# A change to a kernel

A Trainium2 kernel in raw Bass. Each change is traced through the code before it is run; then its result is given, and at the end why.

## The inputs

From the reference program:

~~~python
D_MODEL = 1024
BATCH = 1
SEQ = 1024
DEPTH = 1
DEC_BATCH = 8
DEC_SEQ = 4
PAST_LEN = 4096
PAGE_SIZE = 128
M_HEADS = 4
M_HEAD_DIM = D_MODEL // M_HEADS
M_WIDTH = M_HEADS * M_HEAD_DIM
M_CHUNK = 128
A_HEADS = 16
A_KV_HEADS = 4
A_GROUP = A_HEADS // A_KV_HEADS
A_HEAD_DIM = D_MODEL // A_HEADS
A_Q_WIDTH = A_HEADS * A_HEAD_DIM
A_KV_WIDTH = A_KV_HEADS * A_HEAD_DIM
WINDOW = 128
ROPE_DIM = A_HEAD_DIM // 4
ROPE_THETA = 500000.0
N_GROUPS = 4
EXPERTS_PER_GROUP = 8
N_EXPERTS = N_GROUPS * EXPERTS_PER_GROUP
TOP_K = 2
EXPERT_FF = D_MODEL // 4
MOE_BLOCK = 128
EPS = 1e-6
SPLITS = (M_WIDTH, M_WIDTH, M_WIDTH, M_WIDTH, 2 * M_HEADS, A_Q_WIDTH, A_KV_WIDTH, A_KV_WIDTH, D_MODEL, D_MODEL)
IN_WIDTH = sum(SPLITS)
kernel_name = 'hybrid_mlstm_swa_hmoe_step'
_drawn_inputs = setup_inputs
def setup_inputs(seed: int = 0) -> dict:
    key = jax.random.key(seed)
    ks = jax.random.split(key, 32)
    f32 = jnp.float32
    nrm = lambda k, shape, scale: jax.random.normal(k, shape, f32) * scale
    cache_rows = min(WINDOW, PAST_LEN)
    b_if = jnp.concatenate([
        nrm(ks[8], (DEPTH, M_HEADS), 0.1),
        jnp.broadcast_to(jnp.linspace(3.0, 6.0, M_HEADS, dtype=f32), (DEPTH, M_HEADS)) + nrm(ks[9], (DEPTH, M_HEADS), 0.1),
    ], axis=-1)
    return {
        'x_prompt': nrm(ks[0], (BATCH, SEQ, D_MODEL), 1.0),
        'x_sample': nrm(ks[1], (DEC_BATCH, DEC_SEQ, D_MODEL), 1.0),
        'state_C': nrm(ks[2], (DEPTH, DEC_BATCH, M_HEADS, M_HEAD_DIM, M_HEAD_DIM), 0.05),
        'state_n': nrm(ks[3], (DEPTH, DEC_BATCH, M_HEADS, M_HEAD_DIM), 0.05),
        'state_m': nrm(ks[4], (DEPTH, DEC_BATCH, M_HEADS), 1.0),
        'cache_k': nrm(ks[5], (DEPTH, DEC_BATCH, cache_rows, A_KV_HEADS, A_HEAD_DIM), 1.0),
        'cache_v': nrm(ks[6], (DEPTH, DEC_BATCH, cache_rows, A_KV_HEADS, A_HEAD_DIM), 1.0),
        'w_in': nrm(ks[7], (DEPTH, D_MODEL, IN_WIDTH), D_MODEL ** -0.5),
        'b_if': b_if,
        'norm_mix': 1.0 + nrm(ks[10], (DEPTH, D_MODEL), 0.05),
        'mlstm_norm': 1.0 + nrm(ks[11], (DEPTH, M_WIDTH), 0.05),
        'attn_sinks': nrm(ks[12], (DEPTH, A_HEADS), 0.5),
        'w_proj_a': nrm(ks[13], (DEPTH, M_WIDTH, D_MODEL), M_WIDTH ** -0.5),
        'w_proj_b': nrm(ks[14], (DEPTH, A_Q_WIDTH, D_MODEL), A_Q_WIDTH ** -0.5),
        'w_out': nrm(ks[15], (DEPTH, D_MODEL, D_MODEL), D_MODEL ** -0.5),
        'norm_ffn': 1.0 + nrm(ks[16], (DEPTH, D_MODEL), 0.05),
        'w_group': nrm(ks[17], (DEPTH, D_MODEL, N_GROUPS), D_MODEL ** -0.5),
        'b_group': nrm(ks[18], (DEPTH, N_GROUPS), 0.01),
        'w_router': nrm(ks[19], (DEPTH, D_MODEL, N_EXPERTS), D_MODEL ** -0.5),
        'b_router': nrm(ks[20], (DEPTH, N_EXPERTS), 0.01),
        'w_gate_e': nrm(ks[21], (DEPTH, N_EXPERTS, D_MODEL, EXPERT_FF), D_MODEL ** -0.5),
        'w_up_e': nrm(ks[22], (DEPTH, N_EXPERTS, D_MODEL, EXPERT_FF), D_MODEL ** -0.5),
        'w_down_e': nrm(ks[23], (DEPTH, N_EXPERTS, EXPERT_FF, D_MODEL), EXPERT_FF ** -0.5),
        'norm_final': 1.0 + nrm(ks[24], (D_MODEL,), 0.05),
    }
def setup_inputs(seed=0):
    import zlib
    import numpy as np
    out = dict(_drawn_inputs(seed))
    spreads = {}
    factors = {'attn_sinks': 7.528, 'b_group': 3.593, 'b_router': 3.135}
    for name, (base, spread) in spreads.items():
        noise = np.random.default_rng([zlib.crc32(name.encode()), seed]).standard_normal(out[name].shape)
        drawn = base * np.exp(spread * noise) if base else spread * noise
        out[name] = jnp.asarray(drawn.astype(out[name].dtype))
    for name, factor in factors.items():
        out[name] = (out[name] * factor).astype(out[name].dtype)
    return out
~~~

## The kernel

This version passes the check below. Parts that the changes do not touch are left out, as marked.

~~~python
from contextlib import ExitStack
import numpy as np
import concourse.bass as bass
from concourse import mybir
F32 = mybir.dt.float32
F32R = mybir.dt.float32r
BF16 = mybir.dt.bfloat16
I32 = mybir.dt.int32
U32 = mybir.dt.uint32
ALU = mybir.AluOpType
ACT = mybir.ActivationFunctionType
AX = mybir.AxisListType
D = 1024
KT = D // 128
TP = 1024
NPT = TP // 128
NB, DS = 8, 4
TS = NB * DS
T = TP + TS
NT = NPT + 1
NC = 352
NG = T // NC
MH, MD = 4, 256
AH, AG, AD = 16, 4, 64
WIN = 128
NX = 4
NGRP, EPG, NE, FF = 4, 8, 32, 256
CW = 256
CHUNK = KT * CW
NOVER = (2 * T) // 128
NBLK = NE + NOVER
# ... lines 32 to 47 left out
def rows(t):
    return 128 if t < NPT else TS
def build(nc, x_prompt, x_sample, state_C, state_n, state_m, cache_k, cache_v, w_in, b_if, norm_mix,
# ... lines 51 to 59 left out
    x2_d = nc.dram_tensor("x2_scratch", (T, D), F32, kind="Internal").ap()
# ... lines 61 to 63 left out
    yp = y_prompt[0]
    ys_out = y_sample.rearrange("b t d -> (b t) d")
# ... lines 66 to 73 left out
    with ctx:
        def sem(name):
            return ctx.enter_context(nc.semaphore(name))
        def alloc(stack, name, shape, dt=F32):
            return stack.enter_context(nc.sbuf_tensor(name, shape, dt))
# ... lines 79 to 90 left out
        def C(name, p=128):
            o, w = OFF[name]
            return cst[0:p, o:o + w]
        s1 = ExitStack()
        with s1:
# ... lines 96 to 139 left out
            with sc_:
                nd = alloc(sc_, "nd", [128, NT, MD + 1])
# ... lines 142 to 182 left out
        with s3:
            a3 = lambda n, s, dt=F32: alloc(s3, n, s, dt)
# ... lines 185 to 190 stand in the diff
                mixT = b3("mixT", [128, KT, T])
                sgt = [b3(f"sgt{i}", [128, T]) for i in range(2)]
                tmp3 = b3("tmp3", [128, NC])
        s4 = ExitStack()
        with s4:
            a4 = lambda n, s, dt=F32: alloc(s4, n, s, dt)
            idx = a4("idx", [128, 2, NBLK], I32)
            slot = a4("slot", [128, 2, NT], I32)
            wgt = a4("wgt", [128, 2, NT])
            ovt = a4("ovt", [1, 2, NOVER], I32)
            s4a = ExitStack()
            with s4a:
                b4 = lambda n, s, dt=F32: alloc(s4a, n, s, dt)
                x2 = b4("x2", [128, NT, D])
                s4n = ExitStack()
                with s4n:
# ... lines 207 to 214 stand in the diff
                LE = b4("LE", [128, NT, NE])
                m8 = b4("m8", [128, NT, 8])
                i8 = b4("i8", [128, NT, 8], U32)
                v8 = b4("v8", [128, NT, 8])
                j8 = b4("j8", [128, NT, 8], U32)
# ... lines 220 to 225 stand in the diff
                R = b4("R", [128, NT + 1, NE])
                RO = b4("RO", [128, 2, NT, NE])
# ... lines 228 to 234 stand in the diff
                ovf = b4("ovf", [1, 2, NOVER])
# ... lines 236 to 242 stand in the diff
                stg = stage + [c4(f"stg{i}", [128, CHUNK]) for i in range(4)]
                xg = [c4(f"xg{i}", [128, D]) for i in range(2)]
                xh = [c4(f"xh{i}", [128, KT, 128], F32R) for i in range(2)]
                xl = [c4(f"xl{i}", [128, KT, 128], F32R) for i in range(2)]
                ixs = [c4(f"ixs{i}", [128, 1], I32) for i in range(2)]
                dxs = [c4(f"dxs{i}", [128, 1], I32) for i in range(2)]
                sg_ = c4("sg_", [128, FF])
                hh = c4("hh", [128, FF])
# ... lines 251 to 263 stand in the diff
        WL = [w[:, :] for w in wlo] + [fl[:, i * CHUNK:(i + 1) * CHUNK] for i in range(4)]
        pb = [ctx.enter_context(nc.psum_tensor(f"pb{i}", [128, 512], F32)) for i in range(4)]
        pw = ctx.enter_context(nc.psum_tensor("pw", [128, 2, 512], F32))
        pq = ctx.enter_context(nc.psum_tensor("pq", [128, 2, 512], F32))
# ... lines 268 to 275 left out
        ld_x = [sem(f"ld_x{i}") for i in range(NX)]
# ... lines 277 to 346 left out
        ld_n = sem("ld_n")
# ... lines 348 to 350 left out
        f_tr = sem("f_tr")
# ... lines 352 to 354 left out
        q_sg = sem("q_sg")
        q_mm = sem("q_mm")
        q_ev = sem("q_ev")
        mx_hi = sem("mx_hi")
        mx_lo = sem("mx_lo")
        ld_x2 = sem("ld_xs")
# ... lines 361 to 367 left out
        st_h = [sem(f"st_h{i}") for i in range(2)]
        n_tr = sem("n_tr")
        n_tc = sem("n_tc")
        n_lg = sem("n_lg")
        n_lc = sem("n_lc")
        init_r = sem("init_r")
        r_v = sem("r_v")
# ... lines 375 to 382 stand in the diff
        e_xh = sem("e_xh")
        e_xl = sem("e_xl")
# ... lines 385 to 395 left out
        f_o = sem("f_o")
        st_f = [sem(f"st_f{i}") for i in range(NX)]
# ... lines 398 to 418 left out
        def tok(t):
            return slice(t * 128, t * 128 + rows(t))
# ... lines 421 to 440 left out
        def _(sp):
# ... lines 442 to 448 left out
            for t in range(NT):
                if t >= NX:
                    sp.wait_ge(x_n, t - NX + 1)
                sp.dma_start(xt[t % NX][0:rows(t), :], xrows(t)).then_inc(ld_x[t % NX], 16)
                if t == 0:
                    sp.dma_start(gB[:, :], norm_mix.to_broadcast([128, D])).then_inc(ld_c, 16)
# ... lines 455 to 491 left out
            def qkv(dst, src, sem_):
# ... lines 493 to 496 left out
                sp.dma_start(dst[:, ZK:ZO], src[:, ZK:ZO]).then_inc(sem_, 16)
            for i in range(4):
                for b in range(2):
                    sp.wait_ge(X_tr, BL(i, b - 2))
                    qkv(X[b], zt_d[tok(2 * i + b), :], ld_X[b])
                    if i == 1 and b == 0:
# ... lines 503 to 507 left out
                        for cache, dst in ((cache_k, kc), (cache_v, vc)):
                            sp.dma_start(dst[:, :, :], cache[0].rearrange("b w g d -> w b (g d)")).then_inc(ld_b, 16)
# ... lines 510 to 524 left out
            sp.dma_start(tng[:, :], mlstm_norm.to_broadcast([128, D])).then_inc(ld_n, 16)
            for n in range(2 * NT):
# ... lines 527 to 529 left out
                if n >= NX:
                    sp.wait_ge(f_tr, n - NX + 1)
                sp.dma_start(tin[n % NX][0:rows(t), :], (hm_d, o_d)[p][tok(t), :]).then_inc(ld_t[n % NX], 16)
# ... lines 533 to 535 left out
                if t == NT - 1:
                    for k in range(KT):
                        r = KT * p + k
                        if r >= 2:
                            sp.wait_ge(q_ev, 3 * (r - 1))
                        sp.dma_start(sgt[r % 2][:, :], zg_d[r * 128:(r + 1) * 128, :]).then_inc(ld_q[r % 2], 16)
# ... lines 542 to 550 stand in the diff
                sp.dma_start(wr[:, :, 0:NGRP], w_group[0].rearrange("(k p) n -> p k n", p=128)).then_inc(ld_r, 16)
                sp.dma_start(wr[:, :, NGRP:NGRP + NE], w_router[0].rearrange("(k p) n -> p k n", p=128)).then_inc(ld_r, 16)
# ... lines 553 to 558 left out
            for t in range(NT):
                sp.wait_ge(o_ev, 3 * NT + t + 1)
                sp.dma_start(x2_d[tok(t), :], x2[0:rows(t), t, :]).then_inc(st_x, 16)
            def expert_weights(e, par, n, back, ms=range(3)):
                for m in ms:
# ... lines 564 to 567 left out
                    sp.dma_start(stg[s][:, :].rearrange("p (k n) -> p k n", k=KT if m < 2 else 2), src
                                 ).then_inc(ld_w[s], 16)
            sp.wait_ge(r_v, R_END)
            sp.wait_ge(st_x, 16 * NT)
            for i in range(2):
# ... lines 573 to 582 stand in the diff
                    used_ = sp.value_load(ovt[0:1, 0, bass.ds(j, 1)], min_val=0, max_val=1)
                    e_ = sp.value_load(ovt[0:1, 1, bass.ds(j, 1)], min_val=0, max_val=NE - 1)
                    with sp.If(used_ > 0):
                        expert_weights(e_, 0, j * 3 + (N_MOE + 3 * NE), 3)
                    with sp.Else():
                        sp.nop()
            with sp.Else():
                sp.nop()
# ... lines 591 to 607 stand in the diff
        def _(pe):
            for s in (m_s1, m_qc, m_nu, m_cu, u_cu, w_use, X_tr, a_s, a_pt, a_pv,
                      e_xt, e_gu, e_ht, e_y):
                pe.sem_inc(s, AHEAD)
            ident = C("ident")
# ... lines 613 to 698 left out
            def s3(h, b):
                if b == 0:
                    pe.wait_ge(m_kb, h + 2)
                    pe.wait_ge(m_ce, K(h, NPT - 1))
# ... lines 703 to 707 left out
            def gate_columns():
                pe.wait_ge(gv_r, 1)
                for t in range(NT):
                    if t >= 2:
                        pe.wait_ge(gq_c, t - 1)
                    pe.transpose(AB[t % 2][0:rows(t), 0:128], gq[:, tok(t)], ident).then_inc(gq_t, 1)
                pe.wait_ge(gq_c, NT)
# ... lines 715 to 863 left out
            TB = [[pb[2], pb[3]], [pw[:, 0, :], pw[:, 1, :]]]
            pe.wait_ge(b_v, 2)
            for p in range(2):
                def transposed(t):
# ... lines 868 to 874 left out
                    transpose_tile(tin[n % NX], rows(t), TB[n % 2]).then_inc(f_tr, 1)
# ... lines 876 to 890 left out
            for c in range(4):
                for t in range(NT + 3 if c == 3 else NT):
                    q = NT * c + t
                    if t < NT:
# ... lines 895 to 898 left out
                        if c == 0:
                            pe.wait_ge(mx_lo, t + 1)
# ... lines 901 to 910 left out
                    if c == 3 and t >= 3:
                        u = t - 3
                        if u == 0:
                            pe.wait_ge(ld_r, 80)
                        pe.wait_ge(n_tc, u + 1)
# ... lines 916 to 922 stand in the diff
            pe.wait_ge(n_lc, NT)
            pe.matmul(pq[:, 0, 0:NT * NE], C("ustrict"), A[:, :, :].rearrange("p t e -> p (t e)"),
                      start=True, stop=False)
            pe.matmul(pq[:, 0, 0:NT * NE], onesf[:, :], Ac[:, 0:NT, :].rearrange("p t e -> p (t e)"),
                      start=False, stop=True)
            pe.matmul(pq[:, 1, 0:NE], onesf[:, :], Ac[:, NT, :], start=True, stop=True).then_inc(r_p, 1)
            pe.wait_ge(r_v, 3)
# ... lines 930 to 932 left out
            pe.wait_ge(r_v, R_END)
            def transposes_x(e, par, k):
                pe.wait_ge(e_x[par], k * 16 + 16)
# ... lines 936 to 1014 left out
        def _(act):
# ... lines 1016 to 1020 left out
            def copy(out, in_, scale=1.0):
                return act.activation(out, in_, ACT.Copy, scale=scale)
            def split_hi(n, st, sl, lds, back=2):
                act.wait_ge(ld_w[st], lds)
                act.wait_ge(w_use, W(n - back))
                copy(WH[sl], stg[st][:, :]).then_inc(w_hi, 1)
# ... lines 1027 to 1029 left out
            for t in range(NT + 2):
                if t < NT:
                    act.wait_ge(ld_x[t % NX], 16 * (t // NX + 1))
# ... lines 1033 to 1037 left out
                if t >= 2:
                    u = t - 2
                    act.wait_ge(x_t, u + 1)
                    for g in range(2):
                        i_ = copy(aTh[:, 4 * g:4 * g + 4, tok(u)],
                                  XB[u % 3][g].rearrange("p (a b) -> p a b", a=4)[:, :, 0:rows(u)])
                    i_.then_inc(x_hi, 1)
                if t == 2:
                    act.wait_ge(ld_g, 64)
                    copy(wifh[:, :, :], wif[:, :, :]).then_inc(gw_h, 1)
            split_hi(0, 0, 0, lds(0))
            for g in range(NG):
# ... lines 1050 to 1052 left out
                copy(gf[:, gsl], ZB[(g + 1) % 2][32:36, 0:NC]).then_inc(z_ev, 1)
# ... lines 1054 to 1065 left out
            def m_step(h, c):
# ... lines 1067 to 1071 left out
                if c < NT - 1:
                    act.wait_ge(m_cu, K(h, prev(c)))
                    copy(kw[c % 2][:, :], b[:, 256:512], scale=hcol[:, c, 3:4]).then_inc(m_kw, 1)
            def t1_step(h, c):
# ... lines 1076 to 1078 left out
                copy(t1[0:n, :], pq[0:n, 1, 0:MD + 1], scale=hcol[0:n, c, 1:2]).then_inc(m_t1, 1)
# ... lines 1080 to 1085 left out
            with act.Fori(0, MH) as h:
                split_hi(h * 4 + 1, 1, 1, lds(1, h, 4))
                for j in range(12):
                    m, ft, n_ = j // 6, j % 6 // 3, j % 3
                    act.wait_ge(z_mm, h * 30 + (G_M + 1 + j))
                    dst = (qT, kT)[m][:, ft, n_ * NC:(n_ + 1) * NC]
                    copy(dst, ZB[j % 2][:, 0:NC], scale=(1.0, MD ** -0.5)[m]).then_inc(z_ev, 1)
# ... lines 1093 to 1100 left out
                for j in range(18):
                    t, n = j % 9, rows(j % 9)
                    act.wait_ge(z_mm, h * 30 + (G_M + 13 + j))
                    if j < 9:
                        copy(v1[0:n, t, 0:MD], ZB[j % 2][0:n, 0:CW]).then_inc(z_ev, 1)
                    else:
                        act.wait_ge(z_st[t % 2], zst_h(h, t))
                        copy(zo[t % 2][0:n, :], ZB[j % 2][0:n, 0:CW]).then_inc(z_ev, 1)
# ... lines 1109 to 1116 left out
                    if j >= 9:
                        square(h, j - 9)
                        act.wait_ge(z_ev, h * 30 + (G_M + 13 + j))
                        act.dma_start(zt_d[tok(t), bass.ds(h * CW, CW)], zo[t % 2][0:n, :]).then_inc(z_st[t % 2], 16)
            with act.Fori(0, 3) as i:
                split_hi(i * 2 + (N_D + 1), 1, 1, lds(N_D + 1, i, 2))
                for j in range(18):
# ... lines 1124 to 1126 left out
                    copy(zo[j % 2][0:n, :], ZB[j % 2][0:n, 0:CW]).then_inc(z_ev, 1)
# ... lines 1128 to 1132 left out
            def filler_out(i, b, f):
                act.wait_ge(z_mm, i * 12 + (G_G + 6 * b + f + 1))
                act.wait_ge(zg_st[f % 2], i * 96 + 16 * (3 * b + f // 2 + 1))
                copy(go[f % 2][:, :], ZB[f % 2][:, 0:NC]).then_inc(z_ev, 1)
# ... lines 1137 to 1139 left out
            def exps(i, b, u):
# ... lines 1141 to 1144 left out
                for e in range(2):
                    h = 2 * u + e
                    i_ = act.activation(Pm[u % 2][:, e, :], Sm[u % 2][:, e, :], ACT.Exp, bias=nmx[:, h:h + 1],
                                        accum_out=den[:, h:h + 1])
                i_.then_inc(a_e, 1)
# ... lines 1150 to 1152 left out
            with act.Fori(0, NPT // 2) as i:
                for b in range(2):
# ... lines 1155 to 1159 left out
                    copy(kTs[b][:, :, :], pw[:, 0, 0:256].rearrange("p (j t) -> p j t", j=2)).then_inc(X_ev, 1)
# ... lines 1161 to 1169 left out
            for k in range(4):
                i_ = copy(kTc[:, :, 2 * k:2 * k + 2, :].rearrange("p g b w -> p b g w"),
                          pb[k][:, :].rearrange("p (b g w) -> p b g w", b=2, g=2))
            i_.then_inc(b_a, 1)
# ... lines 1174 to 1177 left out
            copy(kTn[:, :, :], pw[:, 0, 256:320].rearrange("p (g t) -> p g t", g=2)).then_inc(b_a, 1)
# ... lines 1179 to 1182 left out
            TB = [[pb[2], pb[3]], [pw[:, 0, :], pw[:, 1, :]]]
            for p in range(2):
                split_hi(N_PA + 4 * p + 1, 1, 1, lds(N_PA + 4 * p + 1))
                for t in range(NT + 1):
# ... lines 1187 to 1191 left out
                    if t >= 1:
                        u, k = n - 1, rows(t - 1)
                        act.wait_ge(f_tr, u + 1)
                        if u == NT:
                            act.wait_ge(q_mm, 24)
                        for g in range(2):
                            i_ = copy(aTh[:, 4 * g:4 * g + 4, tok(t - 1)],
                                      TB[u % 2][g].rearrange("p (a b) -> p a b", a=4)[:, :, 0:k]
                                      if u % 2 else TB[0][g][:, :].rearrange("p (a b) -> p a b", a=4)[:, :, 0:k])
                        i_.then_inc(f_hi, 1)
                for r in range(KT * p, KT * (p + 1)):
                    act.wait_ge(ld_q[r % 2], 16 * (r // 2 + 1))
                    act.activation(sgt[r % 2][:, :], sgt[r % 2][:, :], ACT.Sigmoid).then_inc(q_sg, 1)
# ... lines 1205 to 1210 left out
            for t in range(NT):
                copy(aTh[:, :, tok(t)], mixT[:, :, tok(t)]).then_inc(mx_hi, 1)
            for c in range(3):
                split_hi(N_WO + c + 1, (c + 1) % 2, (c + 1) % 2, lds(N_WO + c + 1))
            for t in range(NT + 1):
                if t < NT:
                    n = rows(t)
                    act.wait_ge(o_ev, 3 * NT + t + 1)
                    if t >= 2:
                        act.wait_ge(n_h, t - 1)
                        act.wait_ge(n_tr, t - 1)
                        act.wait_ge(st_h[t % 2], 16 * (t // 2))
                    act.activation(h2[t % 2][0:n, :], x2[0:n, t, :], ACT.Square,
                                   accum_out=ssum[0:n, t:t + 1]).then_inc(n_sq, 1)
# ... lines 1225 to 1235 stand in the diff
                split_hi(N_MOE + m, m, m, lds(N_MOE + m))
            act.wait_ge(r_v, 1)
# ... lines 1238 to 1242 left out
            def split_one(par, k, n, m, back):
# ... lines 1244 to 1246 left out
                copy(WH[s], stg[s][:, :]).then_inc(w_hi, 1)
# ... lines 1248 to 1250 left out
            def x_high(e, par):
                act.wait_ge(e_xt, E(e))
                for g in range(2):
                    i_ = copy(xh[par][:, 4 * g:4 * g + 4, :], TB[0][g][:, :].rearrange("p (a b) -> p a b", a=4))
                i_.then_inc(e_xh, 1)
            def h_high(e):
                act.wait_ge(e_ht, E(e))
                copy(hTh[:, :, :], pb[0][:, 0:256].rearrange("p (a b) -> p a b", a=2)).then_inc(e_hi, 1)
            def y_out(e, par, k):
                act.wait_ge(e_y, E(e))
                act.wait_ge(st_y[par], k * 16 + 16)
                copy(yo[par][:, :].rearrange("p (a n) -> p a n", a=2), pq[:, :, :]).then_inc(e_yc, 1)
# ... lines 1263 to 1272 left out
            act.wait_ge(r_v, R_END)
# ... lines 1274 to 1307 left out
        def _(ve):
# ... lines 1309 to 1313 left out
            def split_lo(n, st, sl):
                ve.wait_ge(w_hi, n + 1)
                ve.tensor_tensor(WL[sl], stg[st][:, :], WH[sl].bitcast(F32), ALU.subtract).then_inc(w_lo, 1)
# ... lines 1317 to 1336 left out
            for t in range(NT + 3):
# ... lines 1338 to 1343 left out
                if t >= 3:
                    u = t - 3
                    ve.wait_ge(x_hi, u + 1)
                    for g in range(2):
                        i_ = ve.tensor_tensor(aTl[:, 4 * g:4 * g + 4, tok(u)],
                                              XB[u % 3][g].rearrange("p (a b) -> p a b", a=4)[:, :, 0:rows(u)],
                                              aTh[:, 4 * g:4 * g + 4, tok(u)].bitcast(F32), ALU.subtract)
                    i_.then_inc(x_lo, 1)
# ... lines 1352 to 1356 left out
            def gates():
# ... lines 1358 to 1395 left out
                ve.tensor_tensor(chk(g2), mpre[:, 0, :].unsqueeze(2).to_broadcast([MH, NPT, 128]),
                                 chk(gM), ALU.subtract)
                ve.tensor_tensor(seq(g2), mpre[:, 1, :].unsqueeze(2).to_broadcast([MH, NB, DS]),
                                 seq(gM), ALU.subtract).then_inc(gv_s, 1)
                ve.tensor_tensor(chk(gf), chk(gi), chk(gM)[:, :, 127:128].to_broadcast([MH, NPT, 128]),
# ... lines 1401 to 1413 stand in the diff
                ve.wait_ge(hp_o, h + 1)
                ve.wait_ge(st_pc, h * 32 + 16)
                ve.tensor_scalar(nmh[:, :], nmrow[:, :], cst[0:MH, bass.ds(h + OFF["ident"][0], 1)], None,
                                 ALU.mult)
                for q in range(4):
                    i_ = ve.tensor_copy(hcol[:, :, q:q + 1], gcol[:, :, bass.ds(h + 32 * q, 1)])
# ... lines 1420 to 1425 left out
                ve.nop().then_inc(h_set, 1)
# ... lines 1427 to 1434 left out
            def numer(h, c):
# ... lines 1436 to 1440 left out
                ve.tensor_tensor(nd[0:n, c, :], pq[0:n, 0, 0:MD + 1], t1[0:n, :], ALU.add).then_inc(m_nd, 1)
# ... lines 1442 to 1450 left out
            def head_end(h):
# ... lines 1452 to 1468 left out
                ve.tensor_tensor(nd[:, :, 0:MD], nd[:, :, 0:MD], sc.unsqueeze(2).to_broadcast([128, NT, MD]),
                                 ALU.mult).then_inc(hp_o, 1)
            ve.sem_inc(hp_o, 1)
            with ve.Fori(0, MH) as h:
                split_lo(h * 4 + 1, 1, 1)
                with ve.If(h < 1):
# ... lines 1475 to 1482 stand in the diff
                                          C("bmq").rearrange("p (b t) -> p b t", b=NB), ALU.mult)
                i_.then_inc(m_qm, 1)
                split_lo(h * 4 + 3, 1, 1)
# ... lines 1486 to 1593 left out
            for p in range(4):
                ve.tensor_copy(sPT[:, p, 0:2, :], pb[p][:, 0:256].rearrange("p (k t) -> p k t", k=2))
                i_ = ve.tensor_copy(sPT[0:TS, p, 2, :], pb[p][0:TS, 256:384])
            i_.then_inc(b_v, 1)
# ... lines 1598 to 1605 left out
            TB = [[pb[2], pb[3]], [pw[:, 0, :], pw[:, 1, :]]]
# ... lines 1607 to 1611 left out
            for p in range(2):
                split_lo(N_PA + 4 * p + 1, 1, 1)
                for t in range(NT + 1):
# ... lines 1615 to 1617 left out
                    if t >= 1:
                        u, k = n - 1, rows(t - 1)
                        ve.wait_ge(f_hi, u + 1)
                        for g in range(2):
                            bank = TB[u % 2][g] if u % 2 else TB[0][g][:, :]
                            i_ = ve.tensor_tensor(aTl[:, 4 * g:4 * g + 4, tok(t - 1)],
                                                  bank.rearrange("p (a b) -> p a b", a=4)[:, :, 0:k],
                                                  aTh[:, 4 * g:4 * g + 4, tok(t - 1)].bitcast(F32), ALU.subtract)
                        i_.then_inc(f_lo, 1)
                for c in range(4):
                    for f in range(6):
# ... lines 1629 to 1631 left out
                        ve.wait_ge(q_sg, r + 1)
# ... lines 1633 to 1640 left out
                        if f == 1 and c > 0:
                            n = N_PA + 4 * p + c + 1
                            split_lo(n, n % 2, n % 2)
            for t in range(NT):
                ve.wait_ge(mx_hi, t + 1)
                ve.tensor_tensor(aTl[:, :, tok(t)], mixT[:, :, tok(t)], aTh[:, :, tok(t)].bitcast(F32), ALU.subtract
# ... lines 1647 to 1652 stand in the diff
            def logits(t):
                n = rows(t)
                ve.wait_ge(n_lg, t + 1)
                ve.tensor_tensor(LG[0:n, t, 0:NGRP], pq[0:n, t % 2, 0:NGRP], rb[0:n, 0:NGRP], ALU.add)
                ve.tensor_tensor(LE[0:n, t, :], pq[0:n, t % 2, NGRP:NGRP + NE], rb[0:n, NGRP:NGRP + NE], ALU.add
# ... lines 1658 to 1682 left out
            def bc(a, shape, *at):
                for k in at:
                    a = a.unsqueeze(k)
                return a.to_broadcast(shape)
            gidx, w2, dv, xv_, pg, nm = (r1[:, k, :] for k in range(6))
            io = C("iota")
# ... lines 1689 to 1712 left out
            ve.tensor_tensor(dv, v8[:, :, 1], v8[:, :, 0], ALU.subtract).then_inc(r_v, 1)
# ... lines 1714 to 1717 left out
            for k in range(2):
                ve.tensor_tensor(O[:, k, :, :], bc(io[:, 0:NE], [128, NT, NE], 1), bc(ee[:, k, :], [128, NT, NE], 2),
                                 ALU.is_equal)
            ve.drain()
            for k in range(2):
                ve.tensor_tensor(O[:, k, :, :], O[:, k, :, :], bc(C("valid"), [128, NT, NE], 2), ALU.mult)
# ... lines 1724 to 1735 stand in the diff
            ve.tensor_scalar(w2, xv_, 1.0, None, ALU.add)
            ve.drain()
# ... lines 1738 to 1741 left out
            ve.tensor_tensor(wgt[:, 1, :], wgt[:, 0, :], xv_, ALU.mult)
            ve.wait_ge(r_p, 1)
# ... lines 1744 to 1749 stand in the diff
            ov, incl, base, seen = (cnt[:, k, :] for k in range(4))
            ve.tensor_reduce(ov, cmp8[:, :, :], AX.X, ALU.add)
            slv = lambda k: sl[:, k, :]
            r_, b_, q_, rr, blk, t0, mq, place = (slv(k) for k in range(8))
# ... lines 1754 to 1773 left out
            ve.scalar_tensor_tensor(out=t0, in0=b_, scalar=float(NE - 1), in1=q_, op0=ALU.add, op1=ALU.add)
            ve.tensor_scalar(mq, q_, 1.0, None, ALU.min)
            ve.drain()
            ve.tensor_tensor(t0, t0, e_, ALU.subtract)
            ve.drain()
            ve.tensor_tensor(t0, t0, mq, ALU.mult)
            ve.drain()
# ... lines 1781 to 1803 stand in the diff
                             ALU.is_le)
            ve.tensor_scalar(ovf[:, 0, :], io[0:1, 0:NOVER], incl[0:1, NE - 1:NE], None, ALU.is_lt)
# ... lines 1806 to 1820 left out
            ve.nop().then_inc(r_v, 1)
# ... lines 1822 to 1830 left out
            def x_low(e, par):
                ve.wait_ge(e_xh, E(e))
                for g in range(2):
                    i_ = ve.tensor_tensor(xl[par][:, 4 * g:4 * g + 4, :],
                                          TB[0][g][:, :].rearrange("p (a b) -> p a b", a=4),
                                          xh[par][:, 4 * g:4 * g + 4, :].bitcast(F32), ALU.subtract)
                i_.then_inc(e_xl, 1)
# ... lines 1838 to 1861 left out
            with ve.If(any_ > 0):
                with ve.Fori(0, NOVER) as j:
# ... lines 1864 to 1870 left out
                    with ve.Else():
                        ve.nop()
# ... lines 1873 to 1879 stand in the diff
                    ve.wait_ge(ld_x[t % NX], LXF(t))
                    ve.wait_ge(f_y[t % NX], 32 * (t // NX + 1))
                    for k, y in enumerate((y1, y2)):
                        i_ = ve.scalar_tensor_tensor(out=x[0:n, :], in0=y[t % NX][0:n, :],
# ... lines 1884 to 1886 left out
                            ve.drain()
                    i_.then_inc(f_a, 1)
# ... lines 1889 to 1894 stand in the diff
                    ve.wait_ge(n_sq, NT + t + 1)
                    ve.tensor_scalar(msq[0:rows(t), t:t + 1], ssum[0:rows(t), t:t + 1], 1.0 / D, EPS,
                                     ALU.mult, ALU.add).then_inc(n_ms, 1)
        @block.gpsimd
        def _(gp):
# ... lines 1900 to 1915 left out
            with gp.Fori(0, MH) as h:
                gp.wait_ge(m_ce, K(h, NPT - 1))
# ... lines 1918 to 1936 left out
                gp.dma_start(hm_d[0:TP, bass.ds(h * MD, MD)].rearrange("(t p) e -> p t e", p=128),
                             nd[:, 0:NPT, 0:MD]).then_inc(st_hm, 16)
                gp.dma_start(hm_d[TP:T, bass.ds(h * MD, MD)], nd[0:TS, NPT, 0:MD]).then_inc(st_hm, 16)
# ... lines 1940 to 1954 left out
            gp.wait_ge(ld_n, 16)
# ... lines 1956 to 1963 left out
            for t in range(NT + 1):
# ... lines 1965 to 1969 left out
                if t >= 1:
                    u = t - 1
                    gp.wait_ge(n_h, u + 1)
                    gp.dma_start(h2_d[tok(u), :], h2[u % 2][0:rows(u), :]).then_inc(st_h[u % 2], 16)
            def column(k, e):
                return idx[:, k, e:e + 1] if isinstance(e, int) else idx[:, k, bass.ds(e, 1)]
            def gather(e, par):
                gp.wait_ge(e_xt, E(e - 2))
                gp.tensor_copy(ixs[par][:, :], column(0, e)
                               ).then_inc(e_ix, 1)
                gp.wait_ge(e_ix, e + 1)
                gp.sem_inc(carry[2], 1)
                gp.indirect_dma_start(out=xg[par][:, :], out_offset=None, in_=h2_d,
                                      in_offset=bass.IndirectOffsetOnAxis(ap=ixs[par][:, 0:1], axis=0),
                                      bounds_check=T - 1, oob_is_err=False).then_inc(e_x[par], 16)
# ... lines 1985 to 1991 left out
                                      oob_is_err=False).then_inc(st_y[par], 16)
            gp.wait_ge(r_v, R_END)
# ... lines 1994 to 2004 stand in the diff
                store_y(2 * i, 0)
                gather(2 * i + 4, 0)
                store_y(2 * i + 1, 1)
            gather(NE - 1, 1)
# ... lines 2009 to 2102 left out
~~~

## The check

Each version is built for the chip and then run in the instruction-level simulator with its race detector on. The run must end, and the outputs must be finite and agree with the reference within bounds. A version can fail by a data race, a semaphore race, a deadlock, NaN or inf, wrong values, a read of memory that it has not written, or a refusal by the build. The simulator fills memory that was never written with NaN and refuses most reads of bytes that still belong to an earlier tile. The race detector takes semaphore waits and drains, with what follows from them, as order. Queue order serves between TensorE's matmuls and transposes, except in the row-tile case below; on another engine it does not order a compute instruction's write after an earlier compute instruction's read, whatever the distance. It also counts as data races, when nothing orders them, two engines on one PSUM bank and 32-partition quadrant, reads included; two matmuls from different row tiles of one tiling mode into one bank and quadrant; and two Pool instructions in which different Q7 cores both read or both write the same 16 partitions, the cores being counted from each operand's start partition. A wait on an engine's compute instruction covers its earlier compute instructions. Most reads of SBUF or PSUM bytes last written under another tensor's name are refused, padding included.

## Change 1, to the kernel above

~~~diff
--- before.py
+++ after.py
@@ -185,6 +185,7 @@
             s3b = ExitStack()
             with s3b:
                 b3 = lambda n, s, dt=F32: alloc(s3b, n, s, dt)
+                b3("pad3", [128, 2 * NBLK + 4 * NT + 2 * NOVER + 32])
                 tng = b3("tng", [128, D])
                 tt = [b3(f"tt{i}", [128, D]) for i in range(2 * NX)]
                 tin, tmo = tt[0::2], tt[1::2]
@@ -207,8 +208,10 @@
                     gF = alloc(s4n, "gF", [128, D])
                     h2 = [alloc(s4n, f"h2{i}", [128, D]) for i in range(2)]
                 OR = b4("OR", [128, 2 * NT, 128])
-                b4("rest", [128, 3 * D - 2 * NT * 128])
-                h2T = b4("h2T", [128, KT, 128])
+                emp = b4("emp", [128, 2, NBLK])
+                cmp8 = b4("cmp8", [128, NE, 8])
+                b4("rest", [128, 3 * D - 2 * NT * 128 - 2 * NBLK - 8 * NE])
+                h2T = [b4(f"h2T{i}", [128, KT, 128]) for i in range(2)]
                 wr = b4("wr", [128, KT, 128])
                 rb = b4("rb", [128, 36])
                 LG = b4("LG", [128, NT, 8])
@@ -220,6 +223,9 @@
                 r1 = b4("r1", [128, 16, NT])
                 gmk = b4("gmk", [128, NT, NGRP])
                 ee = b4("ee", [128, 2, NT])
+                smk = b4("smk", [128, NE, NT])
+                Ae = b4("Ae", [128, NE, NT])
+                cum = b4("cum", [128, NE, NT])
                 O = b4("O", [128, 2, NT, NE])
                 A = b4("A", [128, NT, NE])
                 Ac = b4("Ac", [128, NT + 1, NE])
@@ -228,7 +234,6 @@
                 onesf = b4("onesf", [128, 128])
                 cnt = b4("cnt", [128, 4, NE])
                 thr = b4("thr", [128, 8])
-                cmp8 = b4("cmp8", [128, NE, 8])
                 cmpq = b4("cmpq", [128, 2 * NT, 8])
                 ge = b4("ge", [128, NT, NGRP])
                 sl = b4("sl", [128, 8, 2 * NT])
@@ -236,7 +241,6 @@
                 cmp = b4("cmp", [1, NOVER, NE])
                 OB = b4("OB", [128, 2 * NT, 2, NBLK])
                 big = b4("big", [128, 1])
-                emp = b4("emp", [128, 2, NBLK])
             s4b = ExitStack()
             with s4b:
                 c4 = lambda n, s, dt=F32: alloc(s4b, n, s, dt)
@@ -251,13 +255,13 @@
                 hTh = c4("hTh", [128, 2, 128], F32R)
                 hTl = c4("hTl", [128, 2, 128], F32R)
                 yo = [c4(f"yo{i}", [128, D]) for i in range(2)]
+                xr = [c4(f"xr{i}", [128, D]) for i in range(NX)]
             s4c = ExitStack()
             with s4c:
                 d4 = lambda n, s, dt=F32: alloc(s4c, n, s, dt)
-                xr = [d4(f"xr{i}", [128, D]) for i in range(NX)]
+                gE = d4("gE", [128, D])
                 y1 = [d4(f"y1{i}", [128, D]) for i in range(NX)]
                 y2 = [d4(f"y2{i}", [128, D]) for i in range(NX)]
-                gE = d4("gE", [128, D])
         fh = aTh[:, :, :].rearrange("p k t -> p (k t)")
         fl = aTl[:, :, :].rearrange("p k t -> p (k t)")
         WH = [w[:, :] for w in whi] + [fh[:, i * CHUNK:(i + 1) * CHUNK] for i in range(4)]
@@ -375,8 +379,8 @@
         r_a = sem("r_a")
         r_p = sem("r_p")
         st_x = sem("st_x")
+        e_ix = sem("e_ix")
         m_end = sem("m_end")
-        e_ix = sem("e_ix")
         e_dx = sem("e_dx")
         e_x = [sem(f"e_x{i}") for i in range(2)]
         e_xt = sem("e_xt")
@@ -542,9 +546,11 @@
                         if k % 2 == 1:
                             c = k // 2 + 2
                             weights(N_PA + 4 * p + c, cols(proj[p + c // 4], (c % 4) * CW))
-            sp.wait_ge(mx_lo, NT)
+            sp.wait_ge(f_tr, 2 * NT)
+            sp.wait_ge(q_sg, 2 * KT)
             for t in range(NT):
                 sp.dma_start(x2[0:rows(t), t, :], xrows(t)).then_inc(LX2(t)[0], 16)
+            sp.wait_ge(mx_lo, NT)
             sp.dma_start(gF[:, :], norm_ffn.to_broadcast([128, D])).then_inc(ld_r, 16)
             sp.wait_ge(init_r, 1)
             with nc.allow_non_contiguous_dma(reason="36 columns"):
@@ -573,10 +579,17 @@
                 sp.wait_ge(st_h[i], 16 * ((NT + 1 - i) // 2))
             sp.wait_ge(w_lo, W(N_MOE - 1))
             expert_weights(0, 0, N_MOE, 3, ms=[2])
+            sp.wait_ge(e_x[0], 16)
             with sp.Fori(0, NE // 2 - 1) as i:
                 expert_weights(2 * i + 1, 1, i * 6 + (N_MOE + 3), 6)
                 expert_weights(2 * i + 2, 0, i * 6 + (N_MOE + 6), 6)
             expert_weights(NE - 1, 1, N_MOE + 3 * (NE - 1), 6)
+            def x_again(t):
+                if t >= NX:
+                    sp.wait_ge(st_f[t % NX], 16 * (t // NX))
+                sp.dma_start(xr[t % NX][0:rows(t), :], x2_d[tok(t), :]).then_inc(ld_x[t % NX], 16)
+            for t in range(NX):
+                x_again(t)
             any_ = sp.value_load(ovt[0:1, 0, 0:1], min_val=0, max_val=1)
             with sp.If(any_ > 0):
                 with sp.Fori(0, NOVER) as j:
@@ -591,17 +604,12 @@
                 sp.nop()
             sp.wait_ge(m_end, 1)
             sp.dma_start(gE[:, :], norm_final.unsqueeze(0).to_broadcast([128, D])).then_inc(ld_n, 16)
-            for t in range(-NX, NT):
-                if t >= 0:
-                    sp.wait_ge(f_o, t + 1)
-                    dst = yp[tok(t), :] if t < NPT else ys_out
-                    sp.dma_start(dst, xr[t % NX][0:rows(t), :]).then_inc(st_f[t % NX], 16)
-                u = t + NX
-                if u < NX or (t >= 1 and u - 1 < NT):
-                    u = u if u < NX else u - 1
-                    if u >= NX:
-                        sp.wait_ge(st_f[u % NX], 16 * (u // NX))
-                    sp.dma_start(xr[u % NX][0:rows(u), :], x2_d[tok(u), :]).then_inc(ld_x[u % NX], 16)
+            for t in range(NT):
+                sp.wait_ge(f_o, t + 1)
+                dst = yp[tok(t), :] if t < NPT else ys_out
+                sp.dma_start(dst, xr[t % NX][0:rows(t), :]).then_inc(st_f[t % NX], 16)
+                if 1 <= t <= NT - NX:
+                    x_again(t + NX - 1)
             for i in range(NX):
                 sp.wait_ge(st_f[i], 16 * ((NT - 1 - i) // NX + 1))
         @block.tensor
@@ -916,7 +924,7 @@
                         if u >= 2:
                             pe.wait_ge(n_lc, u - 1)
                         for k in range(KT):
-                            mm = pe.matmul(pq[0:rows(u), u % 2, 0:128], h2T[:, k, 0:rows(u)], wr[:, k, :],
+                            mm = pe.matmul(pq[0:rows(u), u % 2, 0:128], h2T[u % 2][:, k, 0:rows(u)], wr[:, k, :],
                                            start=(k == 0), stop=(k == KT - 1))
                         mm.then_inc(n_lg, 1)
             pe.wait_ge(r_v, 2)
@@ -1225,11 +1233,11 @@
                 if t >= 1:
                     u = t - 1
                     act.wait_ge(n_tr, u + 1)
-                    if u >= 1:
-                        act.wait_ge(n_lg, u)
+                    if u >= 2:
+                        act.wait_ge(n_lg, u - 1)
                     for g in range(2):
                         bank = TB[u % 2][g] if u % 2 else TB[0][g][:, :]
-                        i_ = copy(h2T[:, 4 * g:4 * g + 4, 0:rows(u)],
+                        i_ = copy(h2T[u % 2][:, 4 * g:4 * g + 4, 0:rows(u)],
                                   bank.rearrange("p (a b) -> p a b", a=4)[:, :, 0:rows(u)])
                     i_.then_inc(n_tc, 1)
             for m in range(2):
@@ -1401,13 +1409,14 @@
                                  ALU.subtract)
                 ve.tensor_tensor(seq(gf), seq(gi), seq(gM)[:, :, DS - 1:DS].to_broadcast([MH, NB, DS]),
                                  ALU.subtract).then_inc(gv_s, 1)
+            def gate_columns():
                 ve.wait_ge(gi_r, 3)
                 ve.nop().then_inc(gv_r, 1)
                 for t in range(NT):
                     ve.wait_ge(gq_t, t + 1)
                     ve.tensor_copy(gcol[0:rows(t), t, :], AB[t % 2][0:rows(t), 0:128]).then_inc(gq_c, 1)
                 ve.drain()
-                ve.memset(nd[:, :, :], 0.0)
+                ve.memset(nd[:, NT - 1, :], 0.0)
                 ve.drain()
             def head_set(h):
                 ve.wait_ge(m_t1, M(h, -1))
@@ -1475,8 +1484,12 @@
                     gates()
                 with ve.Else():
                     ve.nop()
+                split_lo(h * 4 + 2, 0, 0)
+                with ve.If(h < 1):
+                    gate_columns()
+                with ve.Else():
+                    ve.nop()
                 head_set(h)
-                split_lo(h * 4 + 2, 0, 0)
                 ve.wait_ge(z_ev, h * 30 + (G_M + 12))
                 for d in range(2):
                     i_ = ve.tensor_tensor(qTm[:, d, :, :], qT[:, d, TP:T].unsqueeze(1).to_broadcast([128, NB, TS]),
@@ -1647,6 +1660,8 @@
                                  ).then_inc(mx_lo, 1)
             ve.wait_ge(mx_lo, NT)
             ve.memset(wr[:, :, :], 0.0).then_inc(init_r, 1)
+            ve.memset(smk[:, :, 1:NT], 1.0)
+            ve.memset(smk[:, :, 0:1], 0.0)
             ve.memset(LG[:, :, :], -3e38)
             ve.memset(LE[:, :, :], 0.0)
             ve.memset(onesf[:, :], 1.0)
@@ -1724,12 +1739,13 @@
             ve.memset(Ac[:, 0, :], 0.0)
             ve.drain()
             ve.tensor_tensor(A[:, :, :], O[:, 0, :, :], O[:, 1, :, :], ALU.add)
-            ve.drain()
-            for t in range(NT):
-                i_ = ve.tensor_tensor(Ac[:, t + 1, :], Ac[:, t, :], A[:, t, :], ALU.add)
-                if t < NT - 1:
-                    ve.drain()
-            i_.then_inc(r_v, 1)
+            ve.tensor_tensor(Ae[:, :, :], O[:, 0, :, :].rearrange("p t e -> p e t"),
+                             O[:, 1, :, :].rearrange("p t e -> p e t"), ALU.add)
+            ve.drain()
+            flat = lambda a: a[:, :, :].rearrange("p e t -> p (e t)")
+            ve.tensor_tensor_scan(flat(cum), flat(smk), flat(Ae), 0.0, ALU.mult, ALU.add)
+            ve.drain()
+            ve.tensor_copy(Ac[:, 1:NT + 1, :], cum[:, :, :].rearrange("p e t -> p t e")).then_inc(r_v, 1)
             ve.tensor_scalar(thr[:, :], io[:, 0:8], 128.0, 128.0, ALU.mult, ALU.add)
             ve.wait_ge(r_a, 1)
             ve.tensor_reduce(pg, ge[:, :, :], AX.X, ALU.add)
@@ -1744,6 +1760,8 @@
             ve.tensor_copy(R[:, 0:NT, :], pq[:, 0, 0:NT * NE].rearrange("p (t e) -> p t e", t=NT))
             ve.tensor_copy(R[:, NT, :], pq[:, 1, 0:NE])
             ve.drain()
+            for k in range(2):
+                ve.wait_ge(st_h[k], 16 * ((NT + 1 - k) // 2))
             ve.tensor_tensor(cmp8[:, :, :], bc(R[:, NT, :], [128, NE, 8], 2), bc(thr[:, :], [128, NE, 8], 1), ALU.is_gt)
             ve.tensor_tensor(RO[:, :, :, :], O[:, :, :, :], bc(R[:, 0:NT, :], [128, 2, NT, NE], 1), ALU.mult)
             ve.drain()
@@ -1781,23 +1799,21 @@
             ve.tensor_tensor(blk, t0, e_, ALU.add)
             ve.drain()
             ve.tensor_reduce(place, ro, AX.X, ALU.add)
-            for k in range(2):
-                ve.wait_ge(st_h[k], 16 * ((NT + 1 - k) // 2))
             ve.tensor_tensor(OR[:, :, :], bc(io, [128, 2 * NT, 128], 1), bc(rr, [128, 2 * NT, 128], 2), ALU.is_equal)
-            for k in range(2):
-                ve.tensor_tensor(OB[:, :, k, :], bc(io[:, 0:NBLK], [128, 2 * NT, NBLK], 1),
-                                 bc(blk, [128, 2 * NT, NBLK], 2), ALU.is_equal)
+            ve.tensor_tensor(OB[:, :, 0, :], bc(io[:, 0:NBLK], [128, 2 * NT, NBLK], 1),
+                             bc(blk, [128, 2 * NT, NBLK], 2), ALU.is_equal)
             ve.drain()
             ve.tensor_tensor(place, place, r_, ALU.add)
             ve.drain()
             ve.scalar_tensor_tensor(out=t0.rearrange("p (k t) -> p k t", k=2), in0=place.rearrange(
                 "p (k t) -> p k t", k=2), scalar=1.0, in1=bc(C("valid"), [128, 2, NT], 1), op0=ALU.add, op1=ALU.mult)
+            ve.drain()
+            ve.tensor_tensor(OB[:, :, 1, :], OB[:, :, 0, :], bc(t0, [128, 2 * NT, NBLK], 2), ALU.mult)
+            ve.drain()
             ob = OB[:, :, 0, :].rearrange("p (k t) b -> p k t b", k=2)
             for k in range(2):
-                ve.tensor_tensor(ob[:, k], ob[:, k], bc(C("tokid"), [128, NT, NBLK], 2), ALU.mult)
-            ve.drain()
-            ve.tensor_tensor(OB[:, :, 1, :], OB[:, :, 1, :], bc(t0, [128, 2 * NT, NBLK], 2), ALU.mult
-                             ).then_inc(r_v, 1)
+                i_ = ve.tensor_tensor(ob[:, k], ob[:, k], bc(C("tokid"), [128, NT, NBLK], 2), ALU.mult)
+            i_.then_inc(r_v, 1)
             ve.tensor_copy(slot[:, :, :].rearrange("p k t -> p (k t)"), place)
             ve.tensor_scalar(big[:, :], C("tokid")[:, 0:1], float(2 ** 17), None, ALU.add)
             ve.tensor_tensor(cmp[:, :, :], bc(incl[0:1], [1, NOVER, NE], 1), bc(io[0:1, 0:NOVER], [1, NOVER, NE], 2),
@@ -1873,7 +1889,6 @@
             with ve.Else():
                 ve.nop()
                 ve.nop()
-            ve.wait_ge(ld_n, 32)
             for t in range(NT + 1):
                 if t < NT:
                     n, x = rows(t), xr[t % NX]
@@ -1889,6 +1904,8 @@
                 if t >= 1:
                     u, n, x = t - 1, rows(t - 1), xr[(t - 1) % NX]
                     ve.wait_ge(n_rs, NT + u + 1)
+                    if u == 0:
+                        ve.wait_ge(ld_n, 32)
                     ve.scalar_tensor_tensor(out=x[0:n, :], in0=x[0:n, :], scalar=rstd[0:n, u:u + 1],
                                             in1=gE[0:n, :], op0=ALU.mult, op1=ALU.mult).then_inc(f_o, 1)
                 if t < NT:
@@ -1994,11 +2011,10 @@
             gp.wait_ge(st_x, 16 * NT)
             for i in range(2):
                 gp.wait_ge(st_h[i], 16 * ((NT + 1 - i) // 2))
-            for x in xg:
-                gp.memset(x[:, :], 0.0)
-            gp.drain()
-            gather(0, 0)
-            gather(1, 1)
+            for e in range(2):
+                gp.memset(xg[e][:, :], 0.0)
+                gp.drain()
+                gather(e, e)
             gather(2, 0)
             with gp.Fori(0, NE // 2 - 2) as i:
                 gather(2 * i + 3, 1)
~~~

### Trace

1. The diff in order.
- pad3 goes in front of tng, tt, mixT, sgt and tmp3.
- emp and cmp8 move into the bytes of h2[1]; `rest` shrinks; h2T becomes two buffers; smk, Ae and cum are new.
- xr moves to the end of s4b; s4c becomes gE, y1, y2.
- m_end and e_ix swap creation order.
- SP: x2 loads wait on f_tr and q_sg instead of mx_lo; a wait on e_x[0] is added; the first four xr loads go ahead of m_end; the final loop is rewritten.
- PE and ACT index h2T by u % 2, and the n_lg wait is relaxed.
- VE: gates() is split, the nd memset is narrowed, split_lo(h*4+2) moves up, a scan replaces the running sum, the st_h waits move up, the OB products are reordered, and the ld_n wait moves.
- GP: the memsets of xg are interleaved with gathers.

2. Do x2's early loads touch mixT? NOVER = 2112 // 128 = 16 and NBLK = 48. idx takes 384 B, slot and wgt 72 B each (96 B if rounded to 32), and ovt 128 B, so x2 starts at 656 to 704 B. The pad is 96 + 36 + 32 + 32 = 196 words, or 784 B. x2 is 9 * 1024 words, and so are tng plus eight tt. Thus x2 ends no later than tt's last byte, and mixT begins after it. The s3 and s4 bases coincide as printed, because only the lambda stands before s3b.

3. Are tng and tt free by then? `sp.wait_ge(f_tr, 2 * NT)` covers all eighteen transposes of tin, each downstream of the work that filled it. q_sg 16 covers the ACT sigmoids up to the last sgt tile, and ACT work issued before. gF overlaps mixT and keeps `sp.wait_ge(mx_lo, NT)`. LX2's semaphore lies in left-out lines. The pad of 784 B also moves tng and tt over the older phase's bytes; that layout and the waits at 510 to 524 are left out.

4. h2T. ACT at u = 2 waits for n_lg 1, so matmul 0, the last reader of h2T[0], is done. At u = 8 it waits for 7, which is matmul 6. PE waits `n_tc, u + 1` before reading h2T[u % 2]. Both halves of the copy write 0:rows(u), which is what the matmul reads. The guard on the TB banks before the transposes is in left-out lines 901 to 910; the relaxed wait concerned h2T.

5. emp and cmp8 over h2[1]. OR is 2304 words, ending 256 words into h2[1]; emp has 96, cmp8 256, rest 3072 - 2304 - 96 - 256 = 416, and the sum is 3072. Is cmp8 written before h2 is free? The st_h waits now precede the cmp8 write: k = 0 needs 16 * 5 (tiles 0, 2, 4, 6, 8) and k = 1 needs 16 * 4, matching nine stores. PE's transposes of h2 precede r_p, which VE has already waited for. The emp write is not printed. It shares its bytes with nothing else in s4a, and `big` is computed late.

6. The scan. smk is 0 at t = 0 and 1 elsewhere; its two memsets are disjoint and follow `ve.wait_ge(mx_lo, NT)`. Ae is stored (e, t). Per expert the state resets at t = 0, so cum[e, t] is the sum over tiles 0..t. Ac[:, 1:NT+1] takes cum permuted to (t, e), so Ac[t+1] equals the old running sum, and Ac[0] stays zero. Drains separate Ae, scan and copy. One r_v increment is kept, and A precedes it with a drain. Initial 0.0 with mult then add is a finite recurrence from zero.

7. OB. Old plane 1 was equality * t0; now it is OB0 * t0 while OB0 is still the equality. A drain precedes it (t0 and OB0 landed), and another follows it before `ob` is overwritten in place, which closes the write-after-read. r_v moves to the last product; a wait on it covers the earlier one. The count is unchanged.

8. The nd memset. Tiles 0..7 have 128 rows, and numer writes nd[0:n, c, :] over all MD + 1 columns; tile 8 writes 32 rows. head_end reads all 128 partitions, so only tile 8 needs filler, and it gets it. Later heads leave that filler finite through the multiplication by sc.

9. Can the new place of gate_columns deadlock? VE now waits for w_hi 3 in split_lo(2) before it raises gv_r. ACT's split_hi(2) needs w_use of weight 0 and its own place in lines 1093 to 1100, around the q and k evictions. If PE called gate_columns before those matmuls, PE would wait on gv_r and the cycle would close. The PE call site is left out, as is ACT's exact order. What is printed: gv_s stays in gates(), ahead of split_lo(2), so ACT's gate exponentials do not depend on the moved part. head_set still follows gate_columns, so gcol is written before hcol copies it, with a drain. The printed lines show no cycle; this remains the open risk.

10. xr in s4b. Sizes: stg 32768, xg 8192, xh and xl 16384, sg_ and hh 2048, hTh and hTl 2048, yo 8192, xr 16384, about 86 KB; s4a is close to the same. The full SBUF total cannot be formed. SP waits for R_END before these loads, so the routing buffers underneath are dead, and no s4b neighbour shares xr. st_x covers the x2_d stores. s4c is 36864 B, over stg and xg[0]; gE is loaded after m_end, where xr[0] used to be. The GP wait for y1 and y2 is left out, but they lie over expert buffers as they did.

11. Final loop. First loads are 0..3; t = 1 loads tile 4 after st_f[0] reaches 16; t = 5 loads tile 8 after st_f[0] reaches 32. This is the old sequence, so ld_x counts match LXF. The ld_n 32 wait now stands at u = 0, immediately ahead of the first gE read.

12. e_x[0] on SP. gather(0, 0) gives 16 and depends on no later SP load. gather(2, 0) waits on e_xt of expert 0, itself behind PE's wait for 16, so no other increment can meet SP's wait. GP: xg[1] is cleared and drained before gather(1, 1); its e_ix wait is 2. The semaphore swap changes names' order only.

13. Forecast: the riskiest new access is the early x2 load, closed by the pad of 784 B against at most 704 B and by f_tr 18. The largest unseen risk is the place of PE's gate_columns, followed by the shift over the older phase. No printed line leads to a failure, so a pass is expected.

Verdict before the run: it passes the check (chance of passing: 71 in 100).

### Result

The version passed the check.

## Why change 1 passed

A near version failed with a data race:

~~~text
RaceCondition: Single-core race (core 0)
READ(mixT) without proper synchronization with prior op WRITE(x2) that updates ld_xs to 64, but this READ only waited on ld_xs >= 0. The prior op is SDMA packets on HWDGE queue of SP (qSPDynamicHW) engines 0,1,2,3,4,5,6,7,8,9,10,11,12,13,14,15 (#199 on engine 0).
Prior Instruction I-372 :  SP DMACopy out=[dt.float32@x2_set+8192:[[9216, 32], [1, 1024]]] in=[dt.float32@in_x_sample_set:[[1024, 32], [1, 1024]]] queue=qSPDynamicHW mode=Copy oob_is_err=True cce_op=AluOpType.bypass single_packet=False ant_dge_precooked=True  update:S[ld_xs]+=16
[cut]
~~~

From that version to this one (the hunks that bear on the fault; 9 others are left out):

~~~diff
--- before.py
+++ after.py
@@ -186,5 +186,5 @@
             with s3b:
                 b3 = lambda n, s, dt=F32: alloc(s3b, n, s, dt)
-                b3("pad3", [128, 2 * NBLK + 4 * NT + 2 * NOVER])
+                b3("pad3", [128, 2 * NBLK + 4 * NT + 2 * NOVER + 32])
                 tng = b3("tng", [128, D])
                 tt = [b3(f"tt{i}", [128, D]) for i in range(2 * NX)]
~~~

The weakest place is the early x2 load. It used to follow `sp.wait_ge(mx_lo, NT)`, so no mixT reader remained. It now follows waits on f_tr and q_sg instead, while mixT is still in use, so only placement keeps x2 off mixT.

x2 is 9 × 1024 words, as are tng plus eight tt tiles, so the pad must cover everything allocated before x2. Those are idx 384 B, slot 72, wgt 72 and ovt 128, which is 656 B raw. The near version's pad is 164 words, also exactly 656 B, yet its run reports READ(mixT) against WRITE(x2) at `x2_set+8192`. That is element offset 8 × 1024, the last x2 tile, whose end meets the start of mixT.

Raw sizes would just fit, so likely each allocation is rounded. With 32 B steps slot and wgt take 96 B each, giving 704 B against a pad of 656 B (672 B if rounded too). The `+ 32` words make it 784 B, enough for 704 B.

The deciding rule comes from the code and the message: a DMA's write and an engine's read of shared bytes need a wait between them, and this mixT read "only waited on ld_xs >= 0".

On a chip. No chip run of this version is shown, and a pass in the simulator leaves that open.

The trace in hindsight. Step 2 decided it: 784 B of pad against at most 704 B. It already considered the rounding on which the near version likely failed.

Step 5 is false where it says emp "shares its bytes with nothing else in s4a". emp holds words 2304 to 2399 of the overlay, and h2[1] holds 2048 to 3071, as that step's own heading says. The emp write is not printed, so its order after the h2 stores rested on left-out lines.

Step 9 (where PE calls gate_columns) and step 3 (LX2, and the shift over the older phase) also rested on left-out lines. The pass settles these doubts for the checker: no deadlock and no race was reported. The 32 B rounding stays likely, since no printed line states it.

To carry over. When a load into overlaid SBUF is moved ahead of the wait that freed a neighbouring tensor, add up both layouts with allocation rounding. A pad equal to the raw byte sum can leave the load's last tile on a live buffer.
